# A change to a kernel

A Trainium2 kernel in Tile for eight cores. Each change is traced through the code before it is run; then its result is given, and at the end why.

## The inputs

From the reference program:

~~~python
D_MODEL = 1024
BATCH = 1
SEQ = 512
DEPTH = 2
N_META = 16
BLOCK = 128
WINDOW = 128
ATT_HEADS = 8
ATT_KV_HEADS = 2
HEAD_DIM = 64
SSM_HEADS = 16
SSM_HEAD_DIM = 64
SSM_INNER = SSM_HEADS * SSM_HEAD_DIM
SSM_GROUPS = 2
SSM_STATE = 64
SSM_CONV = 4
CONF_DIM = D_MODEL
CONF_KERNEL = 31
D_FF = 4 * D_MODEL
EPS = 1e-6
LN_EPS = 1e-5
Q_W = ATT_HEADS * HEAD_DIM
KV_W = ATT_KV_HEADS * HEAD_DIM
BC_W = SSM_GROUPS * SSM_STATE
XBC_W = SSM_INNER + 2 * BC_W
S_Q = Q_W
S_K = S_Q + KV_W
S_V = S_K + KV_W
S_Z = S_V + SSM_INNER
S_XBC = S_Z + XBC_W
IN_W = S_XBC + SSM_HEADS
MIX_W = Q_W + SSM_INNER
N_EVEN = (DEPTH + 1) // 2
N_ODD = DEPTH // 2
FRONT_PAD = BLOCK - N_META
kernel_name = "hybrid_swa_ssd_conformer_trunk"
~~~

The reference program's inputs, by name, type and shape, before any split over the cores:

~~~text
x: bfloat16 [1, 512, 1024]
meta_tokens: bfloat16 [16, 1024]
mix_norm_even: bfloat16 [1, 1024]
w_in: bfloat16 [1, 1024, 3088]
ssm_conv_w: bfloat16 [1, 4, 1280]
ssm_conv_b: bfloat16 [1, 1280]
dt_bias: bfloat16 [1, 16]
a_log: bfloat16 [1, 16]
d_skip: bfloat16 [1, 16]
ssm_norm_w: bfloat16 [1, 1024]
q_norm: bfloat16 [1, 64]
k_norm: bfloat16 [1, 64]
sinks: bfloat16 [1, 8]
w_out: bfloat16 [1, 1536, 1024]
mix_norm_odd: bfloat16 [1, 1024]
pw1_w: bfloat16 [1, 1024, 2048]
pw1_b: bfloat16 [1, 2048]
dw_w: bfloat16 [1, 31, 1024]
dw_b: bfloat16 [1, 1024]
ln_g: bfloat16 [1, 1024]
ln_b: bfloat16 [1, 1024]
pw2_w: bfloat16 [1, 1024, 1024]
pw2_b: bfloat16 [1, 1024]
mlp_norm: bfloat16 [2, 1024]
w_up: bfloat16 [2, 1024, 4096]
w_down: bfloat16 [2, 4096, 1024]
~~~

## The kernel

This version passes the check below.

~~~python
import numpy as np
import ml_dtypes
import concourse.bass as bass
from concourse import mybir
BF = mybir.dt.bfloat16
F32 = mybir.dt.float32
AF = mybir.ActivationFunctionType
OP = mybir.AluOpType
AX = mybir.AxisListType
EPS = 1e-6
LN_EPS = 1e-5
NEG = -1e30
ALL = ("core_a", "core_b", "hbm")
G8 = [list(range(8))]
def input_shard_spec():
    return {
        "dt_bias": (None, ALL),
        "a_log": (None, ALL),
        "d_skip": (None, ALL),
        "sinks": (None, ALL),
        "ssm_norm_w": (None, ALL),
        "w_out": (None, None, ALL),
        "mix_norm_odd": (None, ALL),
        "dw_w": (None, None, ALL),
        "dw_b": (None, ALL),
        "ln_g": (None, ALL),
        "ln_b": (None, ALL),
        "pw2_w": (None, None, ALL),
        "pw2_b": (None, ALL),
        "mlp_norm": (None, ALL),
        "w_up": (None, None, ALL),
        "w_down": (None, ALL, None),
    }
C_ID, C_TRI, C_ONE, C_BLK, C_SEL, C_DIST = 0, 128, 256, 384, 512, 768
D_M1, D_CUR, D_PREV, D_M2, D_M0 = 0, 17, 145, 273, 290
D_TC, D_TP, D_TM = 435, 563, 691
D_END = 963
C_END = C_DIST + D_END
BIG = 1e30
def _consts():
    c = np.zeros((128, C_END), np.float32)
    p = np.arange(128)[:, None]
    f = np.arange(128)[None, :]
    c[:, C_ID:C_ID + 128] = p == f
    c[:, C_TRI:C_TRI + 128] = p <= f
    c[:, C_ONE:C_ONE + 128] = 1.0
    c[:, C_BLK:C_BLK + 128] = np.where((p // 64) == (f // 64), 1.0 / 64, 0)
    c[0:4, C_SEL:C_SEL + 128] = 1.0
    c[4:8, C_SEL + 128:C_SEL + 256] = 1.0
    d = np.zeros((128, D_END), np.float32)
    j16 = np.arange(16)[None, :]
    cur = np.where(p >= f, p - f, BIG)
    prev = np.where(f > p, p + 128 - f, BIG)
    m0 = np.where(p >= j16, np.minimum(p - j16, 128), BIG)
    m1 = np.minimum(p + 16 - j16, 128)
    d[:, D_M1:D_M1 + 16] = m1
    d[:, D_CUR:D_CUR + 128] = cur
    d[:, D_PREV:D_PREV + 128] = prev
    d[:, D_M2:D_M2 + 16] = 128
    d[:, D_M0:D_M0 + 16] = m0
    d[:, D_TC - 128:D_TC] = cur.T
    d[:, D_TC:D_TC + 128] = cur.T
    d[:, D_TP:D_TP + 128] = prev.T
    d[0:16, D_TM:D_TM + 16] = m0[0:16].T
    d[0:16, D_TM + 16:D_TM + 144] = m1.T
    d[0:16, D_TM + 144:D_TM + 272] = 128
    c[:, C_DIST:C_END] = d
    return c.astype(ml_dtypes.bfloat16)
R_CWX, R_CWB, R_CBX, R_CBB, R_SN, R_QK, R_GO, R_GM = 0, 4, 8, 9, 10, 11, 12, 13
R_BA, R_BG, R_DWB, R_LNG, R_LNB, R_P2B, R_DW = 15, 16, 17, 18, 19, 20, 21
DBG = False
class Half:
    pass
def kernel(tc, ins, outs):
    nc = tc.nc
    out = outs[0]
    V, S, T, P, D = nc.vector, nc.scalar, nc.tensor, nc.gpsimd, nc.sync
    ctab = nc.inline_tensor(_consts(), name="ctab")
    ptab = nc.inline_tensor(
        np.stack([[-(2.0 ** -(h + 1)), 0.0] for h in range(8)]).astype(np.float32), name="ptab")
    pid_s = nc.sync.partition_id()
    pid_a = nc.scalar.partition_id()
    pid_p = nc.gpsimd.partition_id()
    def grp(pid):
        return pid // 4
    from contextlib import ExitStack
    with ExitStack() as es:
        W = es.enter_context(tc.sbuf_pool(name="wts", bufs=1))
        K = es.enter_context(tc.sbuf_pool(name="keep", bufs=1))
        X = es.enter_context(tc.sbuf_pool(name="tmp", bufs=2))
        RX = es.enter_context(tc.sbuf_pool(name="rx", bufs=3))
        PM = es.enter_context(tc.psum_pool(name="pm", bufs=3))
        PA = es.enter_context(tc.psum_pool(name="pa", bufs=2))
        PS = es.enter_context(tc.psum_pool(name="ps", bufs=2))
        PT = es.enter_context(tc.psum_pool(name="pt", bufs=1))
        def dbg(name, ap, shape, dt):
            if DBG:
                t = nc.dram_tensor("dbg_" + name, list(shape), dt)
                nc.sync.dma_start(out=t[tuple(slice(None) for _ in shape)], in_=ap)
        def after(later, earlier, sync=False):
            cls = mybir.DependencyClass.Sync if sync else mybir.DependencyClass.NoSync
            tc.add_manual_dep(later.ins, earlier.ins.name, mybir.DependencyInfo(cls, mybir.DependencyReason.DATA), reason="order")
        xt = K.tile([80, 1024], BF, name="xt")
        x2 = ins["x"][0]
        D.dma_start(out=xt[0:32, :], in_=x2[bass.ds(pid_s * 32, 32), :])
        D.dma_start(out=xt[32:64, :], in_=x2[bass.ds(pid_s * 32 + 256, 32), :])
        S.dma_start(out=xt[64:80, :], in_=ins["meta_tokens"][:, :])
        ct = W.tile([128, C_END], BF, name="ct")
        S.dma_start(out=ct[:, 0:128], in_=ctab[:, 0:128])
        gT = K.tile([128, 8], BF, name="gT")
        S.dma_start(out=gT[:], in_=ins["mix_norm_even"][0].rearrange("(k p) -> p k", p=128))
        ident, tri = ct[:, C_ID:C_ID + 128], ct[:, C_TRI:C_TRI + 128]
        ones, blk64 = ct[:, C_ONE:C_ONE + 128], ct[:, C_BLK:C_BLK + 128]
        ec = K.tile([128, 4], F32, name="ec")
        V.memset(ec[:, 0:2], EPS)
        V.memset(ec[:, 2:3], LN_EPS)
        V.memset(ec[:, 3:4], 43.0)
        c43 = ec[:, 3:4]
        S.add_instruction(mybir.InstLoadActFuncSet(act_func_set_id=6, name=nc.get_next_instruction_name(), engine=S.engine))
        def power(o, i, scale, p, bias=None):
            S.activation(o, i, AF.Ln, scale=scale, bias=ec[0:i.shape[0], 0:1] if bias is None else bias)
            return S.activation(o, o, AF.Exp, scale=p)
        win = W.tile([128, 8, 578], BF, name="win")
        wi = ins["w_in"][0].rearrange("(k p) c -> p k c", p=128)
        g_s = grp(pid_s)
        offs = [(0, 768 + pid_s * 128, 128), (128, 1792 + pid_s * 128, 128), (256, 2816 + g_s * 64, 64),
                (320, 2944 + g_s * 64, 64), (384, pid_s * 64, 64), (448, 512 + g_s * 64, 64),
                (512, 640 + g_s * 64, 64), (576, 3072 + pid_s * 2, 2)]
        def load_win(idx, gate=None):
            for o, src, w in [offs[i] for i in idx]:
                d = D.dma_start(out=win[:, :, o:o + w], in_=wi[:, :, bass.ds(src, w)])
                if gate is not None:
                    after(d, gate, sync=True)
        load_win((4, 5, 6, 7))
        junk = K.tile([80, 1024], BF, name="junk")
        ssx = K.tile([80, 4], F32, name="ssx")
        S.activation(junk[:, 0:560], xt[:, 0:560], AF.Square, accum_out=ssx[:, 0:1])
        V.scalar_tensor_tensor(junk[:, 560:], xt[:, 560:], 1.0, xt[:, 560:], OP.mult, OP.mult, accum_out=ssx[:, 1:2])
        V.tensor_scalar(ssx[:, 2:3], ssx[:, 1:2], 1.0 / 1024, EPS, OP.mult, OP.add)
        power(ssx[:, 3:4], ssx[:, 0:1], 1.0 / 1024, -0.5, bias=ssx[:, 2:3])
        dgx = K.tile([80, 2, 80], BF, name="dgx")
        V.tensor_scalar(dgx[:, 0, :], ident[0:80, 0:80], ssx[:, 3:4], None, OP.mult)
        V.scalar_tensor_tensor(dgx[:, 1, :], ident[0:80, 0:80], ssx[:, 3:4], dgx[:, 0, :], OP.mult, OP.subtract)
        up = [PM.tile([128, 4, 80], F32, name="up", tag="mm") for _ in range(2)]
        for k in range(8):
            for lo in range(2):
                T.matmul(up[k // 4][:, k % 4, :], lhsT=xt[:, k * 128:(k + 1) * 128], rhs=dgx[:, lo, :], start=lo == 0, stop=lo == 1)
        fl = [K.tile([128, 8, 32], BF, name=f"fl{i}") for i in range(2)]
        uT = [K.tile([128, 8, 272], BF, name="uTA", tag="partA"), K.tile([128, 8, 256], BF, name="uTB", tag="partB")]
        def gain_k(j, n):
            return gT[:, 4 * j:4 * j + 4].unsqueeze(2).to_broadcast([128, 4, n])
        for i in range(2):
            for j in range(2):
                v_up = V.tensor_tensor(fl[i][:, 4 * j:4 * j + 4, :], up[j][:, :, 32 * i:32 * i + 32], gain_k(j, 32), OP.mult)
        for j in range(2):
            V.tensor_tensor(uT[0][:, 4 * j:4 * j + 4, 0:16], up[j][:, :, 64:80], gain_k(j, 16), OP.mult)
        def ag(stream, dst, src, pattern="R p f -> S p R f", kind="repeat"):
            with tc.collective(replica_groups=G8, shared_outs=[dst], sems=1, stream=stream) as cc:
                (recv,) = cc.sems
                inc = cc.remote_dma_broadcast_einops(dst, src, remote_sem=recv, **{kind: pattern})
                cc.wait_inc(recv, inc, acquire=[dst])
        def rs(stream, dst, src):
            with tc.collective(replica_groups=G8, shared_outs=[dst], shared_ins=[src], sems=1, stream=stream) as cc:
                (recv,) = cc.sems
                inc = cc.remote_dma_broadcast_einops(dst, src, remote_sem=recv, reduce="R p S f -> S p f", op=OP.add)
                cc.wait_inc(recv, inc, acquire=[dst], acquire_for_writing=[src])
        H = []
        for i in range(2):
            h = Half()
            h.i = i
            h.s = "AB"[i]
            h.nt = (272, 256)[i]
            h.t0 = (0, 272)[i]
            h.blk = [[(0, 16), (16, 128), (144, 128)], [(0, 128), (128, 128)]][i]
            h.b0 = (0, 3)[i]
            H.append(h)
        dA = uT[0][:, :, 16:272].rearrange("p k (r j) -> p k r j", r=8)
        dB = uT[1][:, :, :].rearrange("p k (r j) -> p k r j", r=8)
        ag("A", dA, fl[0][:], "R p k j -> S p k R j")
        ag("B", dB, fl[1][:], "R p k j -> S p k R j")
        prm = K.tile([64, 128], BF, name="prm")
        g_a = grp(pid_a)
        cw = ins["ssm_conv_w"][0]
        cb = ins["ssm_conv_b"]
        sp = K.tile([128, 8], BF, name="sp")
        tb = K.tile([128, 2], F32, name="tb")
        g_p = grp(pid_p)
        P.dma_start(out=sp[:, 0:2], in_=ins["dt_bias"][0:1, :].to_broadcast([128, 2]))
        P.dma_start(out=sp[:, 2:4], in_=ins["a_log"][0:1, :].to_broadcast([128, 2]))
        S.dma_start(out=ct[:, 128:], in_=ctab[:, 128:])
        S.dma_start(out=prm[R_CWX:R_CWX + 4, :], in_=cw[:, bass.ds(pid_a * 128, 128)])
        S.dma_start(out=prm[R_CWB:R_CWB + 4, 0:64], in_=cw[:, bass.ds(g_a * 64 + 1024, 64)])
        S.dma_start(out=prm[R_CWB:R_CWB + 4, 64:128], in_=cw[:, bass.ds(g_a * 64 + 1152, 64)])
        small = [
            (prm[R_QK:R_QK + 1, 0:64], ins["q_norm"][:, :]),
            (prm[R_QK:R_QK + 1, 64:128], ins["k_norm"][:, :]),
            (prm[R_CBX:R_CBX + 1, :], cb[:, bass.ds(pid_p * 128, 128)]),
            (prm[R_CBB:R_CBB + 1, 0:64], cb[:, bass.ds(g_p * 64 + 1024, 64)]),
            (prm[R_CBB:R_CBB + 1, 64:128], cb[:, bass.ds(g_p * 64 + 1152, 64)]),
            (prm[R_SN:R_SN + 1, :], ins["ssm_norm_w"][:, :]),
            (prm[R_GO:R_GO + 1, :], ins["mix_norm_odd"][:, :]),
            (prm[R_GM:R_GM + 2, :], ins["mlp_norm"][:, :]),
            (sp[:, 4:5], ins["sinks"][0:1, :].to_broadcast([128, 1])),
            (tb[:], ptab[bass.ds(pid_p, 1), :].to_broadcast([128, 2])),
            (sp[0:64, 5:6], ins["d_skip"][0:1, 0:1].to_broadcast([64, 1])),
            (sp[64:128, 5:6], ins["d_skip"][0:1, 1:2].to_broadcast([64, 1])),
        ]
        load_win((2, 3, 1, 0), v_up)
        for o, src in small:
            P.dma_start(out=o, in_=src)
        xr = K.tile([128, 4, 128], BF, name="xr")
        xm = K.tile([16, 128], BF, name="xm")
        prm_late = [
            (R_BA, 1, ins["pw1_b"][:, bass.ds(pid_s * 128, 128)]),
            (R_BG, 1, ins["pw1_b"][:, bass.ds(pid_s * 128 + 1024, 128)]),
            (R_DWB, 1, ins["dw_b"][:, :]), (R_LNG, 1, ins["ln_g"][:, :]), (R_LNB, 1, ins["ln_b"][:, :]),
            (R_P2B, 1, ins["pw2_b"][:, :]),
        ]
        prm2 = K.tile([64, 128], BF, name="prm2")
        woa = W.tile([64, 8, 128], BF, name="woa")
        wos = W.tile([128, 8, 128], BF, name="wos")
        wup = [W.tile([128, 8, 512], BF, name=f"wup{i}") for i in range(2)]
        wdn = [W.tile([128, 4, 1024], BF, name=f"wdn{i}") for i in range(2)]
        wp1 = W.tile([128, 8, 256], BF, name="wp1")
        wp2 = W.tile([128, 8, 128], BF, name="wp2")
        p1 = ins["pw1_w"][0].rearrange("(k p) c -> p k c", p=128)
        def late_loads(gate):
            L = []
            L.append(D.dma_start(out=xr[:], in_=x2[:, bass.ds(pid_s * 128, 128)].rearrange("(b p) d -> p b d", p=128)))
            L.append(D.dma_start(out=xm[:], in_=ins["meta_tokens"][:, bass.ds(pid_s * 128, 128)]))
            L.append(D.dma_start(out=woa[:], in_=ins["w_out"][0, 0:512, :].rearrange("(r p) d -> p r d", p=64)))
            L.append(D.dma_start(out=wos[:], in_=ins["w_out"][0, 512:1536, :].rearrange("(r p) d -> p r d", p=128)))
            def load_mlp(i):
                for j in range(2):
                    L.append(D.dma_start(out=wup[i][:, 4 * j:4 * j + 4, :], in_=ins["w_up"][i, j * 512:j * 512 + 512, :].rearrange("(k p) f -> p k f", p=128)))
                for j in range(2):
                    L.append(D.dma_start(out=wdn[i][:, 2 * j:2 * j + 2, :], in_=ins["w_down"][i, j * 256:j * 256 + 256, :].rearrange("(m p) f -> p m f", p=128)))
            load_mlp(0)
            L.append(D.dma_start(out=prm2[R_DW - R_BA:R_DW - R_BA + 31, :], in_=ins["dw_w"][0]))
            for r, n, src in prm_late:
                L.append(D.dma_start(out=prm2[r - R_BA:r - R_BA + n, :], in_=src))
            L.append(D.dma_start(out=wp1[:, :, 0:128], in_=p1[:, :, bass.ds(pid_s * 128, 128)]))
            L.append(D.dma_start(out=wp1[:, :, 128:256], in_=p1[:, :, bass.ds(pid_s * 128 + 1024, 128)]))
            L.append(D.dma_start(out=wp2[:], in_=ins["pw2_w"][0].rearrange("(k p) d -> p k d", p=128)))
            load_mlp(1)
            for d in L:
                after(d, gate, sync=True)
        spf = K.tile([128, 8], F32, name="spf")
        after(V.tensor_copy(spf[:, 0:4], sp[:, 0:4]), v_up)
        na = K.tile([128, 2], F32, name="na")
        S.activation(na[:], spf[:, 2:4], AF.Exp)
        V.tensor_scalar(na[:], na[:], -1.0, None, OP.mult)
        pp = PT.tile([128, 64], BF, name="pp", tag="pt")
        T.transpose(pp[:, 0:15], prm[0:15, :], ident[0:15, 0:15])
        pc = K.tile([128, 24], F32, name="pc")
        after(V.tensor_copy(pc[:, 0:15], pp[:, 0:15]), v_up)
        def col(r):
            return pc[:, r:r + 1]
        V.tensor_scalar(pc[0:64, R_QK:R_QK + 1], pc[0:64, R_QK:R_QK + 1], 0.125, None, OP.mult)
        nb_ = K.tile([128, 2], F32, name="nb_")
        V.tensor_scalar(nb_[:], pc[:, R_CBX:R_CBX + 2], 43.0, None, OP.add)
        cdx = K.tile([128, 9, 128], BF, name="cdx")
        for i in (4, 5, 6, 7, 0, 1, 2, 3):
            V.tensor_scalar(cdx[:, i, :], ident, col(R_CWX + i), None, OP.mult)
        after(V.tensor_copy(spf[:, 4:6], sp[:, 4:6]), v_up)
        bias = K.tile([128, D_END], BF, name="bias")
        V.tensor_scalar(bias[:], ct[:, C_DIST:C_END], tb[:, 0:1], None, OP.mult)
        for o in (D_M1, D_M2, D_M0):
            V.tensor_copy(bias[:, o + 16:o + 17], sp[:, 4:5])
        sk = K.tile([32, 1], F32, name="sk")
        V.tensor_tensor(sk[:], spf[0:32, 4:5], ident[0:32, 16:17], OP.mult)
        V.tensor_scalar(bias[0:32, D_TM:D_TM + 272], bias[0:32, D_TM:D_TM + 272], sk[:], None, OP.add)
        V.tensor_scalar(cdx[:, 8, :], ident, spf[:, 5:6], None, OP.mult)
        xraw = K.tile([128, 3 + 528], BF, name="xraw")
        braw = K.tile([128, 3 + 528], BF, name="braw")
        V.memset(xraw[:, 0:3], 0.0)
        V.memset(braw[:, 0:3], 0.0)
        kT = K.tile([64, 528], BF, name="kT")
        kM = K.tile([64, 17], BF, name="kM")
        V.memset(kM[:, 16:17], 0.0)
        vt = K.tile([128, 5, 128], BF, name="vt")
        P.memset(vt[:, :, 64:128], 1.0)
        P.memset(vt[0:32, 0, 0:64], 0.0)
        st = K.tile([64, 128], F32, name="st")
        def residual():
            hp = PM.tile([128, 528], BF, name="hp", tag="mm")
            T.transpose(hp[:, 0:16], xm[:], ident[0:16, 0:16])
            for b in range(4):
                T.transpose(hp[:, 16 + b * 128:144 + b * 128], xr[:, b, :], ident)
            for h in H:
                h.h = K.tile([128, h.nt], F32, name=f"h0{h.s}")
                S.copy(h.h[:], hp[:, h.t0:h.t0 + h.nt])
        def sigmoid_of(z, bias43, scale, n, nm, on_act=True):
            e = X.tile([128, 272], F32, name="e" + nm, tag="th")[:, 0:n]
            S.activation(e, z, AF.Relu, bias=bias43, scale=scale)
            S.activation(e, e, AF.Exp, bias=c43, scale=-1.0)
            if on_act:
                S.activation(e, e, AF.Ln, bias=1.0)
                S.activation(e, e, AF.Exp, scale=-1.0)
            else:
                V.tensor_scalar(e, e, 1.0, None, OP.add)
                V.reciprocal(e, e)
            return e
        def silu_from(ps, outs_, n, bias43, fbias, nm):
            e = sigmoid_of(ps, bias43, 1.0, n, nm)
            for o, (p0, p1_) in outs_:
                if fbias is None:
                    V.tensor_tensor(o, ps[p0:p1_], e[p0:p1_], OP.mult)
                else:
                    V.scalar_tensor_tensor(o, ps[p0:p1_], fbias[p0:p1_], e[p0:p1_], OP.add, OP.mult)
        def stage_proj(h):
            nt, u, s = h.nt, uT[h.i], h.s
            nb = len(h.blk)
            def proj(o):
                ps = PM.tile([128, 272], F32, name="mm", tag="mm")
                for k in range(8):
                    T.matmul(ps[:, 0:nt], lhsT=win[:, k, o:o + 128], rhs=u[:, k, :], start=k == 0, stop=k == 7)
                return ps[:, 0:nt]
            ps = proj(384)
            sq = X.tile([128, 272], BF, name="sq", tag="sq")
            S.activation(sq[:, 0:nt], ps, AF.Square)
            ms = PA.tile([128, 512], F32, name="at", tag="at")[:, 0:nt]
            T.matmul(ms, lhsT=blk64, rhs=sq[:, 0:nt], start=True, stop=True)
            rq = X.tile([128, 272], F32, name="rq", tag="rq")
            power(rq[:, 0:nt], ms, 1.0, -0.5)
            h.qT = K.tile([64, 272], BF, name="qT" + s)
            V.scalar_tensor_tensor(h.qT[:, 0:nt], ps[0:64], pc[0:64, R_QK:R_QK + 1], rq[0:64, 0:nt], OP.mult, OP.mult)
            V.scalar_tensor_tensor(kT[:, h.t0:h.t0 + nt], ps[64:128], pc[64:128, R_QK:R_QK + 1], rq[64:128, 0:nt], OP.mult, OP.mult)
            if h.i == 0:
                V.tensor_copy(kM[:, 0:16], kT[:, 0:16])
            h.dt = K.tile([128, 3, 2], F32, name="dt" + s)
            h.ahl = K.tile([128, 3, 4], BF, name="ahl" + s)
            if h.i == 0:
                V.memset(h.dt[:, 0, :], 0.0)
            pv = PS.tile([128, 512], F32, name="sd", tag="sd")[:, 0:66 * nb].rearrange("p (b f) -> p b f", b=nb)
            for c, (o, L) in enumerate(h.blk):
                for k in range(8):
                    T.matmul(pv[0:L, c, :], lhsT=u[:, k, o:o + L], rhs=win[:, k, 512:578], start=k == 0, stop=k == 7)
            if h.i == 0:
                S.copy(vt[0:16, 0, 0:64], pv[0:16, 0, 0:64])
                V.tensor_tensor(h.dt[0:16, 0, :], pv[0:16, 0, 64:66], spf[0:16, 0:2], OP.add)
            S.copy(vt[:, h.b0 + nb - 2:h.b0 + nb, 0:64], pv[:, nb - 2:nb, 0:64])
            V.tensor_tensor(h.dt[:, nb - 2:nb, :], pv[:, nb - 2:nb, 64:66], spf[:, 0:2].unsqueeze(1).to_broadcast([128, 2, 2]), OP.add)
            d = h.dt[:, 0:nb, :]
            e1 = X.tile([128, 3, 2], F32, name="e1", tag="e1")[:, 0:nb, :]
            S.activation(e1, d, AF.Abs)
            S.activation(e1, e1, AF.Exp, scale=-1.0)
            S.activation(e1, e1, AF.Ln, bias=1.0)
            V.scalar_tensor_tensor(d, d, 0.0, e1, OP.max, OP.add)
            ad = X.tile([128, 3, 2], F32, name="ad", tag="ad")[:, 0:nb, :]
            V.tensor_tensor(ad, d, na[:].unsqueeze(1).to_broadcast([128, nb, 2]), OP.mult)
            V.tensor_copy(h.ahl[:, 0:nb, 0:2], ad)
            V.tensor_tensor(h.ahl[:, 0:nb, 2:4], ad, h.ahl[:, 0:nb, 0:2], OP.subtract)
            ps = proj(256)
            h.gate = S.copy(braw[:, 3 + h.t0:3 + h.t0 + nt], ps)
            ps = proj(128)
            V.tensor_copy(xraw[:, 3 + h.t0:3 + h.t0 + nt], ps)
            h.Bt = K.tile([64, 272], BF, name="Bt" + s)
            h.Ct = K.tile([64, 272], BF, name="Ct" + s)
            h.xs = K.tile([128, 272], BF, name="xs" + s)
            ps = PM.tile([128, 272], F32, name="mm", tag="mm")[:, 0:nt]
            for k in range(4):
                T.matmul(ps, lhsT=cdx[:, 4 + k, :], rhs=braw[:, h.t0 + k:h.t0 + k + nt], start=k == 0, stop=k == 3)
            silu_from(ps, [(h.Bt[:, 0:nt], (0, 64)), (h.Ct[:, 0:nt], (64, 128))], nt, nb_[:, 1:2], col(R_CBB), "b")
            ps = PM.tile([128, 272], F32, name="mm", tag="mm")[:, 0:nt]
            for k in range(4):
                T.matmul(ps, lhsT=cdx[:, k, :], rhs=xraw[:, h.t0 + k:h.t0 + k + nt], start=k == 0, stop=k == 3)
            silu_from(ps, [(h.xs[:, 0:nt], (0, 128))], nt, nb_[:, 0:1], col(R_CBX), "x")
            ps = proj(0)
            h.sz = K.tile([128, 272], F32, name="sz" + s)
            silu_from(ps, [(h.sz[:, 0:nt], (0, 128))], nt, c43, None, "z")
        def stage_att(h):
            s, nt = h.s, h.nt
            nb = len(h.blk)
            nm = K.tile([128, 3], BF, name="nm" + s)
            for c, (o, L) in enumerate(h.blk):
                b = h.b0 + c
                q = h.qT[:, o:o + L]
                kc = kT[:, h.t0 + o:h.t0 + o + L]
                if b == 0:
                    pieces, bo = [(kM[:], 17)], D_M0
                elif b == 1:
                    pieces, bo = [(kM[:], 17), (kc, 128)], D_M1
                else:
                    pieces, bo = [(kc, 128), (kT[:, h.t0 + o - 128:h.t0 + o], 128), (kM[:], 17)], D_CUR
                n = sum(x[1] for x in pieces)
                sc = PA.tile([128, 512], F32, name="at", tag="at")
                T.matmul(sc[0:L, 0:n], lhsT=ident[0:L, 0:L], rhs=bias[0:L, bo:bo + n], start=True, stop=True)
                f = 0
                for kk, m in pieces:
                    T.matmul(sc[0:L, f:f + m], lhsT=q, rhs=kk, start=False, stop=True, skip_group_check=True)
                    f += m
                V.tensor_reduce(nm[0:L, c:c + 1], sc[0:L, 0:n], AX.X, OP.max, negate=True)
            sm = PA.tile([128, 512], F32, name="at", tag="at")
            if h.i == 0:
                T.matmul(sm[0:17, 0:nt], lhsT=ident[0:17, 0:17], rhs=bias[0:17, D_TM:D_TM + 272], start=True, stop=True)
            else:
                T.matmul(sm[0:17, 0:nt].rearrange("p (c f) -> p c f", c=2), lhsT=ident[0:17, 0:17],
                         rhs=bias[0:17, D_TM + 144:D_TM + 272].unsqueeze(1).to_broadcast([17, 2, 128]), start=True, stop=True)
            T.matmul(sm[0:17, 0:nt], lhsT=kM[:], rhs=h.qT[:, 0:nt], start=False, stop=True, skip_group_check=True)
            slots = []
            for c, (o, L) in enumerate(h.blk):
                if h.b0 + c >= 1:
                    slots.append((c, o, 0))
                if h.b0 + c >= 2:
                    slots.append((c, o, 1))
            ns = len(slots)
            sT = PA.tile([128, 512], F32, name="at", tag="at")
            if h.i == 0:
                T.matmul(sT[:, 0:384], lhsT=ident, rhs=bias[:, D_TC - 128:D_TC + 256], start=True, stop=True)
            else:
                T.matmul(sT[:, 0:512].rearrange("p (c f) -> p c f", c=2), lhsT=ident,
                         rhs=bias[:, D_TC:D_TC + 256].unsqueeze(1).to_broadcast([128, 2, 256]), start=True, stop=True)
            for i, (c, o, p) in enumerate(slots):
                k0 = h.t0 + o - 128 * p
                T.matmul(sT[:, i * 128:i * 128 + 128], lhsT=kT[:, k0:k0 + 128], rhs=h.qT[:, o:o + 128],
                         start=False, stop=True, skip_group_check=True)
            f = 0
            for c, (o, L) in enumerate(h.blk):
                npc = min(h.b0 + c, 2)
                T.matmul(sm[0:17, o:o + L], lhsT=nm[0:L, c:c + 1].to_broadcast([L, 17]), rhs=ident[0:L, 0:L],
                         start=False, stop=True, skip_group_check=True)
                if npc:
                    T.matmul(sT[:, f:f + 128 * npc].rearrange("p (c f) -> p c f", c=npc), lhsT=nm[:, c:c + 1].to_broadcast([128, 128]),
                             rhs=ident.unsqueeze(1).to_broadcast([128, npc, 128]), start=False, stop=True, skip_group_check=True)
                    f += 128 * npc
            pT = X.tile([128, 512], BF, name="pT", tag="pT")
            pM = X.tile([32, 272], BF, name="pM", tag="pM")
            S.activation(pM[0:17, 0:nt], sm[0:17, 0:nt], AF.Exp)
            S.activation(pT[:, 0:128 * ns], sT[:, 0:128 * ns], AF.Exp)
            ov = PA.tile([128, 512], F32, name="at", tag="at")
            T.matmul(ov[:, 0:nt], lhsT=vt[0:17, 0, :], rhs=pM[0:17, 0:nt], start=True, stop=True)
            for i, (c, o, p) in enumerate(slots):
                T.matmul(ov[:, o:o + 128], lhsT=vt[:, h.b0 + c - p, :], rhs=pT[:, i * 128:i * 128 + 128],
                         start=False, stop=True, skip_group_check=True)
            rr = X.tile([64, 272], F32, name="rr", tag="rr")
            V.reciprocal(rr[:, 0:nt], ov[64:128, 0:nt])
            h.att = K.tile([64, 272], BF, name="att" + s)
            V.tensor_tensor(h.att[:, 0:nt], ov[0:64, 0:nt], rr[:, 0:nt], OP.mult)
            h.rxa = K.tile([64, 8, h.nt], BF, name="rxa" + s)
            ag(s, h.rxa[:], h.att[:, 0:nt])
            dbg("att" + s, h.att[:, 0:nt], [64, nt], BF)
            dbg("q" + s, h.qT[:, 0:nt], [64, nt], BF)
        def stage_ssd(h):
            s, nt = h.s, h.nt
            y = PM.tile([128, 272], F32, name="mm", tag="mm")
            T.matmul(y[:, 0:nt], lhsT=cdx[:, 8, :], rhs=h.xs[:, 0:nt], start=True, stop=True)
            groups = [[0], [1, 2]] if h.i == 0 else [[0, 1]]
            for g in groups:
                nc_ = len(g)
                L = h.blk[g[0]][1]
                o0 = h.blk[g[0]][0]
                c0 = g[0]
                first = h.i == 0 and c0 == 0
                bc = PS.tile([128, 512], F32, name="sd", tag="sd")[:, 0:nc_ * 2 * L].rearrange("p (c h l) -> p c h l", c=nc_, h=2)
                for i in range(nc_):
                    for hd in range(2):
                        for lo in range(2):
                            T.matmul(bc[:, i, hd, :], lhsT=h.ahl[0:L, c0 + i, 2 * lo + hd:2 * lo + hd + 1].to_broadcast([L, 128]),
                                     rhs=tri[0:L, 0:L], start=lo == 0, stop=lo == 1)
                cbp = PS.tile([128, 512], F32, name="sd", tag="sd")
                for lo in range(2):
                    T.matmul(cbp[0:L, 256:256 + 2 * nc_].rearrange("p (c h) -> p c h", c=nc_), lhsT=tri[0:L, 0:L],
                             rhs=h.ahl[0:L, c0:c0 + nc_, 2 * lo:2 * lo + 2], start=lo == 0, stop=lo == 1)
                nac = X.tile([128, 4], F32, name="nac", tag="nac")
                V.tensor_scalar(nac[0:L, 0:2 * nc_], cbp[0:L, 256:256 + 2 * nc_], -1.0, None, OP.mult)
                E = X.tile([128, 2, 2, 128], F32, name="E", tag="E")[:, 0:nc_, :, 0:L]
                for i in range(nc_):
                    for hd in range(2):
                        V.tensor_scalar(E[0:L, i, hd, :], bc[0:L, i, hd, :], nac[0:L, 2 * i + hd:2 * i + hd + 1], 0.0, OP.add, OP.min)
                S.activation(E[0:L], E[0:L], AF.Exp)
                Ec = X.tile([64, 2, 2, 128], F32, name="Ec", tag="Ec")[:, 0:nc_, :, 0:L]
                S.activation(Ec, bc[0:64], AF.Exp)
                for i in range(nc_):
                    o = o0 + i * L
                    T.matmul(cbp[0:L, i * 128:i * 128 + L], lhsT=h.Bt[:, o:o + L], rhs=h.Ct[:, o:o + L], start=True, stop=True)
                cbm = X.tile([128, 2, 128], F32, name="cbm", tag="cbm")[:, 0:nc_, 0:L]
                V.tensor_tensor(cbm[0:L], cbp[0:L, 0:256].rearrange("p (c l) -> p c l", c=2)[:, 0:nc_, 0:L],
                                tri[0:L, 0:L].unsqueeze(1).to_broadcast([L, nc_, L]), OP.mult)
                Wt = X.tile([128, 2, 2, 128], BF, name="Wt", tag="Wt")[:, 0:nc_, :, 0:L]
                V.tensor_tensor(Wt[0:L], E[0:L], cbm[0:L].unsqueeze(2).to_broadcast([L, nc_, 2, L]), OP.mult)
                tp = PS.tile([128, 2, 256], BF, name="sd", tag="sd")
                for i in range(nc_):
                    o = o0 + i * L
                    T.transpose(tp[0:L, i, 0:128], h.xs[:, o:o + L], ident)
                    T.transpose(tp[0:L, i, 128:192], h.Bt[:, o:o + L], ident[0:64, 0:64])
                xdt = X.tile([128, 2, 2, 64], BF, name="xdt", tag="xdt")[:, 0:nc_]
                dtb = h.dt[0:L, c0:c0 + nc_, :].unsqueeze(3).to_broadcast([L, nc_, 2, 64])
                V.tensor_tensor(xdt[0:L], tp[0:L, 0:nc_, 0:128].rearrange("p c (h d) -> p c h d", h=2), dtb, OP.mult)
                Bk = X.tile([128, 2, 64], BF, name="Bk", tag="Bk")[:, 0:nc_]
                S.copy(Bk[0:L], tp[0:L, 0:nc_, 128:192])
                xw = X.tile([128, 2, 2, 64], BF, name="xw", tag="xw")[:, 0:nc_]
                V.tensor_tensor(xw[0:L], xdt[0:L], E[0:L, :, :, L - 1:L].to_broadcast([L, nc_, 2, 64]), OP.mult)
                if not first:
                    CE = X.tile([64, 2, 2, 128], BF, name="CE", tag="CE")[:, 0:nc_, :, 0:L]
                    V.tensor_tensor(CE, Ec, h.Ct[:, o0:o0 + nc_ * L].rearrange("p (c l) -> p c l", c=nc_).unsqueeze(2).to_broadcast([64, nc_, 2, L]), OP.mult)
                sp_ = PS.tile([128, 512], F32, name="sd", tag="sd")
                for i in range(nc_):
                    T.matmul(sp_[0:64, i * 128:i * 128 + 128], lhsT=Bk[0:L, i, :], rhs=xw[0:L, i].rearrange("p h d -> p (h d)"), start=True, stop=True)
                for i in range(nc_):
                    o = o0 + i * L
                    for hd in range(2):
                        pr = slice(hd * 64, hd * 64 + 64)
                        T.matmul(y[pr, o:o + L], lhsT=xdt[0:L, i, hd, :], rhs=Wt[0:L, i, hd, :], start=False, stop=True, skip_group_check=True)
                for i in range(nc_):
                    o = o0 + i * L
                    if not first:
                        for hd in range(2):
                            pr = slice(hd * 64, hd * 64 + 64)
                            T.matmul(y[pr, o:o + L], lhsT=self_sb[0][:, pr], rhs=CE[:, i, hd, :], start=False, stop=True, skip_group_check=True)
                    if first:
                        V.tensor_copy(st[:], sp_[0:64, 0:128])
                    else:
                        for hd in range(2):
                            pr = slice(hd * 64, hd * 64 + 64)
                            V.scalar_tensor_tensor(st[:, pr], st[:, pr], Ec[:, i, hd, L - 1:L], sp_[0:64, i * 128 + hd * 64:i * 128 + hd * 64 + 64], OP.mult, OP.add)
                    if not (h.i == 1 and i == nc_ - 1):
                        sb = X.tile([64, 128], BF, name="sb", tag="sb")
                        V.tensor_copy(sb[:], st[:])
                        self_sb[0] = sb
            yz = K.tile([128, 272], F32, name="yz" + s)
            V.tensor_tensor(yz[:, 0:nt], y[:, 0:nt], h.sz[:, 0:nt], OP.mult)
            h.mx = K.tile([128, 272], BF, name="mx" + s)
            S.mul(h.mx[:, 0:nt], yz[:, 0:nt], col(R_SN))
            h.rxs = RX.tile([128, 8, nt], BF, name="rxs" + s, tag="rx" + s)
            ag(s, h.rxs[:], h.mx[:, 0:nt])
            h.ry = ssq_rows(h, yz[:, 0:nt], nt, "y" + s)
            dbg("ssm" + s, h.mx[:, 0:nt], [128, nt], BF)
        self_sb = [None]
        def ssq_rows(h, src, n, nm):
            sq = X.tile([128, 272], BF, name="sq", tag="sq")
            S.activation(sq[:, 0:n], src, AF.Square)
            ps = PT.tile([128, 512], F32, name="pt", tag="pt")
            T.matmul(ps[0:1, 0:n], lhsT=ones[:, 0:1], rhs=sq[:, 0:n], start=True, stop=True)
            pay = K.tile([1, n], BF, name="py" + nm)
            rx = K.tile([8, n], BF, name="ry" + nm)
            S.copy(pay[:], ps[0:1, 0:n])
            ag(h.s, rx[:], pay[:], "R p f -> S (R p) f")
            return rx
        def row_power(rx, n, lhsT, scale, p, tag):
            ps = PT.tile([128, 512], F32, name="pt", tag="pt")
            T.matmul(ps[:, 0:n], lhsT=lhsT, rhs=rx[:, 0:n], start=True, stop=True)
            rb = X.tile([128, 272], F32, name=tag, tag=tag)
            power(rb[:, 0:n], ps[:, 0:n], scale, p)
            return rb
        def send_h(h, gain, blk, nm):
            n = blk[-1][0] + blk[-1][1]
            pay = K.tile([128, n], BF, name="ph" + nm)
            V.tensor_scalar(pay[:], h.h[:], gain, None, OP.mult)
            h.rx = RX.tile([128, 8, n], BF, name="rh" + nm, tag="rx" + h.s)
            ag(h.s, h.rx[:], pay[:])
            h.rq = ssq_rows(h, h.h[:], n, nm)
        def stage_wout(h):
            nt = h.nt
            sel = [ct[0:8, C_SEL + 128 * g:C_SEL + 128 * g + 128] for g in range(2)]
            pa = PM.tile([128, 272], F32, name="mm", tag="mm")[:, 0:nt]
            for r in range(8):
                T.matmul(pa, lhsT=woa[:, r, :], rhs=h.rxa[:, r, :], start=r == 0, stop=r == 7)
            V.tensor_tensor(h.h[:], h.h[:], pa, OP.add)
            ts = []
            for g in range(2):
                rb = row_power(h.ry, nt, sel[g], 1.0 / 512, -0.5, f"rb{g}")
                ps = PM.tile([128, 272], F32, name="mm", tag="mm")[:, 0:nt]
                for r in range(4):
                    T.matmul(ps, lhsT=wos[:, 4 * g + r, :], rhs=h.rxs[:, 4 * g + r, :], start=r == 0, stop=r == 3)
                V.tensor_tensor(rb[:, 0:nt], rb[:, 0:nt], ps, OP.mult)
                V.tensor_tensor(h.h[:], h.h[:], rb[:, 0:nt], OP.add)
        def stage_mlp(h, layer, blk, nm):
            n = blk[-1][0] + blk[-1][1]
            a = X.tile([128, 4, 272], BF, name="a", tag="a")
            for m in range(4):
                ps = PM.tile([128, 272], F32, name="mm", tag="mm")[:, 0:n]
                for k in range(8):
                    T.matmul(ps, lhsT=wup[layer][:, k, m * 128:(m + 1) * 128], rhs=h.rx[:, k, :], start=k == 0, stop=k == 7)
                rl = X.tile([128, 272], F32, name="rl", tag="rl")
                if m % 2 == 0:
                    S.activation(rl[:, 0:n], ps, AF.Relu)
                    S.activation(a[:, m, 0:n], rl[:, 0:n], AF.Square)
                else:
                    V.tensor_scalar(rl[:, 0:n], ps, 0.0, None, OP.max)
                    V.tensor_tensor(a[:, m, 0:n], rl[:, 0:n], rl[:, 0:n], OP.mult)
            part = K.tile([128, 8, n], BF, name="part" + nm, tag="part" + h.s)
            for d in range(8):
                ps = PM.tile([128, 272], F32, name="mm", tag="mm")[:, 0:n]
                for m in range(4):
                    T.matmul(ps, lhsT=wdn[layer][:, m, d * 128:(d + 1) * 128], rhs=a[:, m, 0:n], start=m == 0, stop=m == 3)
                if d % 2 == 0:
                    S.copy(part[:, d, :], ps)
                else:
                    V.tensor_copy(part[:, d, :], ps)
            rbs = row_power(h.rq, n, ones[0:8, :], 1.0 / 1024, -1.0, "rb0")
            red = K.tile([128, n], BF, name="red" + nm)
            rs(h.s, red[:], part[:])
            t = X.tile([128, 272], F32, name="t", tag="t")
            V.tensor_tensor(t[:, 0:n], red[:], rbs[:, 0:n], OP.mult)
            hn = K.tile([128, n], F32, name="hm" + nm)
            V.tensor_tensor(hn[:], h.h[:], t[:, 0:n], OP.add)
            h.h = hn
        for h in H:
            stage_proj(h)
            if h.i == 0:
                late_loads(h.gate)
            stage_att(h)
            stage_ssd(h)
        residual()
        pp2 = PT.tile([128, 64], BF, name="pp2", tag="pt")
        T.transpose(pp2[:, 0:37], prm2[0:37, :], ident[0:37, 0:37])
        pc2 = K.tile([128, 40], F32, name="pc2")
        V.tensor_copy(pc2[:, 0:37], pp2[:, 0:37])
        def col2(r):
            return pc2[:, r - R_BA:r - R_BA + 1]
        half = K.tile([128, 4], F32, name="half")
        V.tensor_scalar(half[:, 0:1], col2(R_BG), 43.0, None, OP.add)
        V.tensor_scalar(half[:, 2:3], col2(R_LNB), 43.0, None, OP.add)
        dwd = K.tile([128, 31, 128], BF, name="dwd")
        for k in range(31):
            V.tensor_scalar(dwd[:, k, :], ident, col2(R_DW + k), None, OP.mult)
        gl = K.tile([128, 30 + 528], BF, name="gl")
        V.memset(gl[:, 0:30], 0.0)
        B2 = [(0, 128), (128, 128)]
        onef = K.tile([8, 128], F32, name="onef")
        V.memset(onef[:], 1.0)
        for h in H:
            stage_wout(h)
            dbg("h1" + h.s, h.h[:], [128, h.nt], F32)
            send_h(h, col(R_GM), h.blk, "1" + h.s)
        for h in H:
            stage_mlp(h, 0, h.blk, "1" + h.s)
            dbg("h2" + h.s, h.h[:], [128, h.nt], F32)
            send_h(h, col(R_GO), h.blk, "2" + h.s)
        def stage_conf1(h):
            n = h.nt
            rbs = row_power(h.rq, n, ones[0:8, :], 1.0 / 1024, -0.5, "rb0")
            pg = PM.tile([128, 272], F32, name="mm", tag="mm")[:, 0:n]
            for k in range(8):
                T.matmul(pg, lhsT=wp1[:, k, 128:256], rhs=h.rx[:, k, :], start=k == 0, stop=k == 7)
            pa = PM.tile([128, 272], F32, name="mm", tag="mm")[:, 0:n]
            for k in range(8):
                T.matmul(pa, lhsT=wp1[:, k, 0:128], rhs=h.rx[:, k, :], start=k == 0, stop=k == 7)
            gg = X.tile([128, 272], F32, name="gg", tag="gg")[:, 0:n]
            V.tensor_tensor(gg, pg, rbs[:, 0:n], OP.mult)
            th = sigmoid_of(gg, half[:, 0:1], 1.0, n, "g")
            aa = X.tile([128, 272], F32, name="aa", tag="aa")[:, 0:n]
            V.tensor_tensor(aa, pa, rbs[:, 0:n], OP.mult)
            V.scalar_tensor_tensor(gl[:, 30 + h.t0:30 + h.t0 + n], aa, col2(R_BA), th, OP.add, OP.mult)
            ps = PM.tile([128, 272], F32, name="mm", tag="mm")[:, 0:256]
            t1 = (16, 272)[h.i]
            for k in range(31):
                T.matmul(ps, lhsT=dwd[:, k, :], rhs=gl[:, t1 + k:t1 + k + 256], start=k == 0, stop=k == 30)
            h.c = K.tile([128, 256], BF, name="c" + h.s)
            S.activation(h.c[:], ps, AF.Identity, bias=col2(R_DWB))
            sq = X.tile([128, 272], BF, name="sq", tag="sq")
            S.activation(sq[:, 0:256], h.c[:], AF.Square)
            pst = PT.tile([128, 512], F32, name="pt", tag="pt")
            T.matmul(pst[0:1, 0:256], lhsT=ones[:, 0:1], rhs=h.c[:], start=True, stop=True)
            T.matmul(pst[0:1, 256:512], lhsT=ones[:, 0:1], rhs=sq[:, 0:256], start=True, stop=True)
            pay = X.tile([1, 512], F32, name="pl" + h.s, tag="E")
            rx = X.tile([8, 512], F32, name="rl" + h.s, tag="Ec")
            S.copy(pay[:], pst[0:1, :])
            ag(h.s, rx[:], pay[:], "R p f -> S (R p) f")
            pm = PA.tile([128, 512], F32, name="at", tag="at")
            T.matmul(pm[:], lhsT=onef[:], rhs=rx[:], start=True, stop=True)
            mean = X.tile([128, 272], F32, name="rb0", tag="rb0")[:, 0:256]
            V.tensor_scalar(mean, pm[:, 0:256], 1.0 / 1024, None, OP.mult)
            m2 = X.tile([128, 272], F32, name="rb1", tag="rb1")[:, 0:256]
            S.activation(m2, pm[:, 0:256], AF.Square, scale=1.0 / 1024)
            V.scalar_tensor_tensor(m2, pm[:, 256:512], 1.0 / 1024, m2, OP.mult, OP.subtract)
            V.tensor_scalar(m2, m2, 0.0, None, OP.max)
            power(m2, m2, 1.0, -0.5, bias=ec[:, 2:3])
            t = X.tile([128, 272], F32, name="gg", tag="gg")[:, 0:256]
            V.tensor_tensor(t, h.c[:], mean, OP.subtract)
            V.tensor_tensor(t, t, m2, OP.mult)
            th = sigmoid_of(t, half[:, 2:3], col2(R_LNG), 256, "l")
            V.tensor_scalar(t, t, col2(R_LNG), col2(R_LNB), OP.mult, OP.add)
            sv = K.tile([128, 256], BF, name="sv" + h.s)
            V.tensor_tensor(sv[:], t, th, OP.mult)
            h.rxc = RX.tile([128, 8, 256], BF, name="rxc" + h.s, tag="rx" + h.s)
            ag(h.s, h.rxc[:], sv[:], "R p f -> S p R f")
        def stage_conf2(h):
            ps = PM.tile([128, 272], F32, name="mm", tag="mm")[:, 0:256]
            for r in range(8):
                T.matmul(ps, lhsT=wp2[:, r, :], rhs=h.rxc[:, r, :], start=r == 0, stop=r == 7)
            o = 16 if h.i == 0 else 0
            hn = K.tile([128, 256], F32, name="hc" + h.s)
            V.scalar_tensor_tensor(hn[:], ps, col2(R_P2B), h.h[:, o:o + 256], OP.add, OP.add)
            h.h = hn
        for h in H:
            stage_conf1(h)
        for h in H:
            stage_conf2(h)
            dbg("h3" + h.s, h.h[:], [128, 256], F32)
            send_h(h, pc[:, R_GM + 1:R_GM + 2], B2, "3" + h.s)
        for h in H:
            stage_mlp(h, 1, B2, "3" + h.s)
            hb16 = K.tile([128, 256], BF, name="hf" + h.s)
            S.copy(hb16[:], h.h[:])
            tp = PA.tile([128, 2, 128], BF, name="at", tag="at")
            for b in range(2):
                T.transpose(tp[:, b, :], hb16[:, b * 128:(b + 1) * 128], ident)
            fo = K.tile([128, 2, 128], BF, name="fo" + h.s)
            V.tensor_copy(fo[:], tp[:])
            ro = RX.tile([128, 2, 8, 128], BF, name="ro" + h.s, tag="rx" + h.s)
            ag(h.s, ro[:], fo[:], "R p b j -> S p b R j")
            t0 = h.i * 256
            D.dma_start(out=out[0, t0:t0 + 256, :].rearrange("(b p) d -> p b d", p=128), in_=ro[:].rearrange("p b r j -> p b (r j)"))
~~~

## The check

Each version is built for the chip and then run in the instruction-level simulator with its race detector on. The run must end, and the outputs must be finite and agree with the reference within bounds. A version can fail by a data race, a semaphore race, a deadlock, NaN or inf, wrong values, a read of memory that it has not written, or a refusal by the build. The simulator fills memory that was never written with NaN and refuses most reads of bytes that still belong to an earlier tile. Tile gives a tile its slot at its first write; tiles of one tag take their slots in the order in which the code first writes them, while other ready work may be reordered; a deadlock over slots is found when the kernel is built.

## Change 1, to the kernel above

~~~diff
--- before.py
+++ after.py
@@ -228,6 +228,9 @@
             L = []
             L.append(D.dma_start(out=xr[:], in_=x2[:, bass.ds(pid_s * 128, 128)].rearrange("(b p) d -> p b d", p=128)))
             L.append(D.dma_start(out=xm[:], in_=ins["meta_tokens"][:, bass.ds(pid_s * 128, 128)]))
+            L.append(D.dma_start(out=prm2[R_DW - R_BA:R_DW - R_BA + 31, :], in_=ins["dw_w"][0]))
+            for r, n, src in prm_late:
+                L.append(D.dma_start(out=prm2[r - R_BA:r - R_BA + n, :], in_=src))
             L.append(D.dma_start(out=woa[:], in_=ins["w_out"][0, 0:512, :].rearrange("(r p) d -> p r d", p=64)))
             L.append(D.dma_start(out=wos[:], in_=ins["w_out"][0, 512:1536, :].rearrange("(r p) d -> p r d", p=128)))
             def load_mlp(i):
@@ -236,9 +239,6 @@
                 for j in range(2):
                     L.append(D.dma_start(out=wdn[i][:, 2 * j:2 * j + 2, :], in_=ins["w_down"][i, j * 256:j * 256 + 256, :].rearrange("(m p) f -> p m f", p=128)))
             load_mlp(0)
-            L.append(D.dma_start(out=prm2[R_DW - R_BA:R_DW - R_BA + 31, :], in_=ins["dw_w"][0]))
-            for r, n, src in prm_late:
-                L.append(D.dma_start(out=prm2[r - R_BA:r - R_BA + n, :], in_=src))
             L.append(D.dma_start(out=wp1[:, :, 0:128], in_=p1[:, :, bass.ds(pid_s * 128, 128)]))
             L.append(D.dma_start(out=wp1[:, :, 128:256], in_=p1[:, :, bass.ds(pid_s * 128 + 1024, 128)]))
             L.append(D.dma_start(out=wp2[:], in_=ins["pw2_w"][0].rearrange("(k p) d -> p k d", p=128)))
@@ -565,11 +565,14 @@
                     T.matmul(ps, lhsT=wos[:, 4 * g + r, :], rhs=h.rxs[:, 4 * g + r, :], start=r == 0, stop=r == 3)
                 V.tensor_tensor(rb[:, 0:nt], rb[:, 0:nt], ps, OP.mult)
                 V.tensor_tensor(h.h[:], h.h[:], rb[:, 0:nt], OP.add)
-        def stage_mlp(h, layer, blk, nm):
-            n = blk[-1][0] + blk[-1][1]
+        def psum_mm(i):
+            pool, tag = ((PM, "mm"), (PS, "sd"))[i % 2]
+            return pool.tile([128, 512], F32, name=tag, tag=tag)
+        def stage_up(h, layer, n):
             a = X.tile([128, 4, 272], BF, name="a", tag="a")
+            h.a = a
             for m in range(4):
-                ps = PM.tile([128, 272], F32, name="mm", tag="mm")[:, 0:n]
+                ps = psum_mm(m)[:, 0:n]
                 for k in range(8):
                     T.matmul(ps, lhsT=wup[layer][:, k, m * 128:(m + 1) * 128], rhs=h.rx[:, k, :], start=k == 0, stop=k == 7)
                 rl = X.tile([128, 272], F32, name="rl", tag="rl")
@@ -579,30 +582,27 @@
                 else:
                     V.tensor_scalar(rl[:, 0:n], ps, 0.0, None, OP.max)
                     V.tensor_tensor(a[:, m, 0:n], rl[:, 0:n], rl[:, 0:n], OP.mult)
+        def stage_down(h, layer, n, nm):
+            a = h.a
             part = K.tile([128, 8, n], BF, name="part" + nm, tag="part" + h.s)
             for d in range(8):
-                ps = PM.tile([128, 272], F32, name="mm", tag="mm")[:, 0:n]
+                ps = psum_mm(d)[:, 0:n]
                 for m in range(4):
                     T.matmul(ps, lhsT=wdn[layer][:, m, d * 128:(d + 1) * 128], rhs=a[:, m, 0:n], start=m == 0, stop=m == 3)
                 if d % 2 == 0:
                     S.copy(part[:, d, :], ps)
                 else:
                     V.tensor_copy(part[:, d, :], ps)
-            rbs = row_power(h.rq, n, ones[0:8, :], 1.0 / 1024, -1.0, "rb0")
-            red = K.tile([128, n], BF, name="red" + nm)
-            rs(h.s, red[:], part[:])
+            h.rbs = row_power(h.rq, n, ones[0:8, :], 1.0 / 1024, -1.0, "rb0")
+            h.red = K.tile([128, n], BF, name="red" + nm)
+            rs(h.s, h.red[:], part[:])
+        def stage_res(h, n, nm):
+            red, rbs = h.red, h.rbs
             t = X.tile([128, 272], F32, name="t", tag="t")
             V.tensor_tensor(t[:, 0:n], red[:], rbs[:, 0:n], OP.mult)
             hn = K.tile([128, n], F32, name="hm" + nm)
             V.tensor_tensor(hn[:], h.h[:], t[:, 0:n], OP.add)
             h.h = hn
-        for h in H:
-            stage_proj(h)
-            if h.i == 0:
-                late_loads(h.gate)
-            stage_att(h)
-            stage_ssd(h)
-        residual()
         pp2 = PT.tile([128, 64], BF, name="pp2", tag="pt")
         T.transpose(pp2[:, 0:37], prm2[0:37, :], ident[0:37, 0:37])
         pc2 = K.tile([128, 40], F32, name="pc2")
@@ -614,20 +614,12 @@
         V.tensor_scalar(half[:, 2:3], col2(R_LNB), 43.0, None, OP.add)
         dwd = K.tile([128, 31, 128], BF, name="dwd")
         for k in range(31):
-            V.tensor_scalar(dwd[:, k, :], ident, col2(R_DW + k), None, OP.mult)
+            P.tensor_scalar(dwd[:, k, :], ident, col2(R_DW + k), None, OP.mult)
         gl = K.tile([128, 30 + 528], BF, name="gl")
         V.memset(gl[:, 0:30], 0.0)
         B2 = [(0, 128), (128, 128)]
         onef = K.tile([8, 128], F32, name="onef")
         V.memset(onef[:], 1.0)
-        for h in H:
-            stage_wout(h)
-            dbg("h1" + h.s, h.h[:], [128, h.nt], F32)
-            send_h(h, col(R_GM), h.blk, "1" + h.s)
-        for h in H:
-            stage_mlp(h, 0, h.blk, "1" + h.s)
-            dbg("h2" + h.s, h.h[:], [128, h.nt], F32)
-            send_h(h, col(R_GO), h.blk, "2" + h.s)
         def stage_conf1(h):
             n = h.nt
             rbs = row_power(h.rq, n, ones[0:8, :], 1.0 / 1024, -0.5, "rb0")
@@ -643,6 +635,7 @@
             aa = X.tile([128, 272], F32, name="aa", tag="aa")[:, 0:n]
             V.tensor_tensor(aa, pa, rbs[:, 0:n], OP.mult)
             V.scalar_tensor_tensor(gl[:, 30 + h.t0:30 + h.t0 + n], aa, col2(R_BA), th, OP.add, OP.mult)
+        def stage_conv(h):
             ps = PM.tile([128, 272], F32, name="mm", tag="mm")[:, 0:256]
             t1 = (16, 272)[h.i]
             for k in range(31):
@@ -658,6 +651,9 @@
             rx = X.tile([8, 512], F32, name="rl" + h.s, tag="Ec")
             S.copy(pay[:], pst[0:1, :])
             ag(h.s, rx[:], pay[:], "R p f -> S (R p) f")
+            h.rxl = rx
+        def stage_ln(h):
+            rx = h.rxl
             pm = PA.tile([128, 512], F32, name="at", tag="at")
             T.matmul(pm[:], lhsT=onef[:], rhs=rx[:], start=True, stop=True)
             mean = X.tile([128, 272], F32, name="rb0", tag="rb0")[:, 0:256]
@@ -684,14 +680,7 @@
             hn = K.tile([128, 256], F32, name="hc" + h.s)
             V.scalar_tensor_tensor(hn[:], ps, col2(R_P2B), h.h[:, o:o + 256], OP.add, OP.add)
             h.h = hn
-        for h in H:
-            stage_conf1(h)
-        for h in H:
-            stage_conf2(h)
-            dbg("h3" + h.s, h.h[:], [128, 256], F32)
-            send_h(h, pc[:, R_GM + 1:R_GM + 2], B2, "3" + h.s)
-        for h in H:
-            stage_mlp(h, 1, B2, "3" + h.s)
+        def stage_out(h):
             hb16 = K.tile([128, 256], BF, name="hf" + h.s)
             S.copy(hb16[:], h.h[:])
             tp = PA.tile([128, 2, 128], BF, name="at", tag="at")
@@ -703,3 +692,52 @@
             ag(h.s, ro[:], fo[:], "R p b j -> S p b R j")
             t0 = h.i * 256
             D.dma_start(out=out[0, t0:t0 + 256, :].rearrange("(b p) d -> p b d", p=128), in_=ro[:].rearrange("p b r j -> p b (r j)"))
+        def mixer(h):
+            stage_att(h)
+            stage_ssd(h)
+        def wout(h):
+            stage_wout(h)
+            dbg("h1" + h.s, h.h[:], [128, h.nt], F32)
+            send_h(h, col(R_GM), h.blk, "1" + h.s)
+        def mlp0(h):
+            stage_up(h, 0, h.nt)
+            stage_down(h, 0, h.nt, "1" + h.s)
+        def res0(h):
+            stage_res(h, h.nt, "1" + h.s)
+            dbg("h2" + h.s, h.h[:], [128, h.nt], F32)
+            send_h(h, col(R_GO), h.blk, "2" + h.s)
+        def pw2(h):
+            stage_conf2(h)
+            dbg("h3" + h.s, h.h[:], [128, 256], F32)
+            send_h(h, pc[:, R_GM + 1:R_GM + 2], B2, "3" + h.s)
+        def mlp1(h):
+            stage_up(h, 1, 256)
+            stage_down(h, 1, 256, "3" + h.s)
+        def res1(h):
+            stage_res(h, 256, "3" + h.s)
+            stage_out(h)
+        A, B = H
+        stage_proj(A)
+        late_loads(A.gate)
+        mixer(A)
+        stage_proj(B)
+        residual()
+        wout(A)
+        mixer(B)
+        mlp0(A)
+        wout(B)
+        res0(A)
+        mlp0(B)
+        stage_conf1(A)
+        res0(B)
+        stage_conv(A)
+        stage_conf1(B)
+        stage_ln(A)
+        stage_conv(B)
+        pw2(A)
+        stage_ln(B)
+        mlp1(A)
+        pw2(B)
+        res1(A)
+        mlp1(B)
+        res1(B)
~~~

### Trace

1. Hunks in order.
 - `late_loads`: the DMAs into `prm2` move ahead of `woa`, `wos` and the MLP weights.
 - `psum_mm(i)` alternates `PM`/"mm" (3 slots) with `PS`/"sd" (2 slots).
 - `stage_mlp` splits into `stage_up`, `stage_down` and `stage_res`, which carry `h.a`, `h.rbs` and `h.red`.
 - The loop with `stage_proj`, `late_loads`, `stage_att`, `stage_ssd`, and the call `residual()`, leave their place above `pp2 = PT.tile(...)`.
 - `dwd` is built by `P.tensor_scalar` instead of `V.tensor_scalar`.
 - The wout and mlp loops go.
 - `stage_conf1` splits into conf1, conv and ln, with `h.rxl` carried across.
 - The final loops become `stage_out`, wrappers, and a straight sequence of calls from `A, B = H`.

2. DMA order in `late_loads`. The destinations are rows 6 to 36 of `prm2` (`R_DW - R_BA` = 21 - 15 = 6, plus 31 = 37) and rows 0 to 5 from `prm_late`. These are the same bytes as before, and every DMA still gets `after(d, gate, sync=True)`. The move inside the function changes no row and no source. `prm2` is written only here.

3. `psum_mm`. Each tile is [128, 512] F32, 2 KiB, one bank. The "mm" slots already hold one bank each, and the "sd" slots already hold [128, 512] F32 tiles. The pools total 3 + 2 + 2 + 1 = 8 banks, unchanged. With n = 272 the slice stays within one bank. For d = 0..7 the slots alternate mm, sd, mm, sd; each tile is read by one copy and then released. No tile is held across another allocation, so no slot cycle arises here.

4. Carried tiles. `h.rbs` has tag "rb0" with 2 slots. First writes run: wout(A), mlp0(A), wout(B), mlp0(B), conf1(A), conf1(B), ln(A), ln(B), and so on.
 - wout(A)'s tile is dead before wout(B) needs its slot.
 - mlp0(A)'s tile is last read in res0(A), which is written before mlp0(B).
 - mlp0(B)'s is last read in res0(B), written before conf1(B), the tile two later.
 - mlp1(A)'s is read in res1(A), before mlp1(B).

 Each holder is finished in code order before its slot is asked for again.

5. `h.a` has tag "a" with 2 slots and is used within one wrapper call. `h.rxl` takes "Ec", and `pay` takes "E"; after the SSD stages only conv(A) and conv(B) use these, two tiles in two slots. `rxA` in `RX` has 3 slots: rxs, rh1, rh2, rxc, rh3, ro; each is read before the third one after it. `partA` has one slot, and its earlier holder, `uT[0]`, is last read in `stage_proj(A)`, before `mlp0(A)`.

6. `gl`. conv(A) reads columns 16 + k to 16 + k + 255, the last being 16 + 30 + 255 = 301. conf1(A) writes 30 to 301, and the memset writes 0 to 29. conv(B) starts at 272 and ends at 557, covered by conf1(A) and conf1(B), which are both earlier in the calls. This closes.

7. `P.tensor_scalar(dwd[:, k, :], ident, col2(R_DW + k), ...)`. The output, `ident` (in `ct`) and `pc2` all lie in SBUF, so the Trainium skill's PSUM page, which bars GpSimd from PSUM, is not offended. The scalar is a [128, 1] F32 column. Each core reads its own partitions of these operands.

8. Does `pc2` itself hold data? It comes from `V.tensor_copy(pc2[:, 0:37], pp2[:, 0:37])`, and `pp2` from `T.transpose(pp2[:, 0:37], prm2[0:37, :], ident[0:37, 0:37])`. The last two lines are not inside any function; they run while the body is being traced, immediately after the `def stage_res` block. So who has written `prm2` by then?

9. Before the change, the loop that calls `late_loads(h.gate)` at `h.i == 0` ran above these lines, so the transpose was recorded after the 7 DMAs. After the change that loop is removed, and the only call is `late_loads(A.gate)`, below `A, B = H` and `stage_proj(A)`, at the very end. `def late_loads` records nothing when defined. `prm2 = K.tile([64, 128], BF, name="prm2")` writes nothing, and no memset of `prm2` is printed.

10. Thus the transpose is the first recorded access to `prm2`. Dependencies follow the access history in code order: the transpose finds no writer to wait for, and the later DMAs become writers after a read. They cannot supply the transpose's data. Nothing else in the printed lines orders them ahead of it; `after(d, gate, sync=True)` ties them to `h.gate` only, which makes them later still. Moving the DMAs up inside `late_loads` (step 2) does not help, since the call itself comes too late.

11. The consequence is on every schedule: 37 rows of `prm2` are read unwritten. As a tile takes its slot at its first write, the read even precedes the slot. If it reached the simulator as a plain read, NaN would be in these bytes and would pass through `pc2` to `half` and `dwd`; the read of unwritten memory is met before that.

12. Other early reads: `ident` was written by the `ct` loads near the top; `onef` and `gl[:, 0:30]` are memset ahead of the stage calls. `stage_wout(A)` reads `h.h` after `residual()`, and `residual()` reads `xr`, `xm` after `late_loads`. `self_sb[0]` carries from mixer(A) to mixer(B), and only stage_ssd allocates "sb". These close.

13. Weighing. The slot reuse, PSUM banks and GpSimd operands hold. The one fault is certain: the transpose of `prm2` stands ahead of `late_loads(A.gate)`. The forecast is a failure by reading memory that was never written; a build-time refusal or deadlock over the unplaced tile is a lesser possibility.

Verdict before the run: it reads memory that it has not written, or goes out of bounds (chance of passing: 3 in 100).

### Result

The version produced NaN or inf.

~~~text
concourse.bass_interp.WorkerFailure: Worker process crashed during simulation: 1 (exit code 1), 2 (exit code 1), 3 (exit code 1), 4 (exit code 1), 5 (exit code 1), 6 (exit code 1), 7 (exit code 1), 8 (exit code 1)
Worker 1 raised bass_rust.NonfiniteError: pp2_268 has 4736 nan elements, 100%
(The other workers' errors are in this exception's `raised`, and on stderr.)
~~~

## Trying a fix

Steps 9 and 10 found this fault. The 4736 NaN elements of `pp2_268` are 37 x 128, the whole transpose of `prm2[0:37, :]`, recorded before `late_loads(A.gate)`. The transpose and its dependents `pc2`, `half` and `dwd` must follow that call.

~~~diff
--- before.py
+++ after.py
@@ -604,16 +604,6 @@
             V.tensor_tensor(hn[:], h.h[:], t[:, 0:n], OP.add)
             h.h = hn
-        pp2 = PT.tile([128, 64], BF, name="pp2", tag="pt")
-        T.transpose(pp2[:, 0:37], prm2[0:37, :], ident[0:37, 0:37])
-        pc2 = K.tile([128, 40], F32, name="pc2")
-        V.tensor_copy(pc2[:, 0:37], pp2[:, 0:37])
         def col2(r):
             return pc2[:, r - R_BA:r - R_BA + 1]
-        half = K.tile([128, 4], F32, name="half")
-        V.tensor_scalar(half[:, 0:1], col2(R_BG), 43.0, None, OP.add)
-        V.tensor_scalar(half[:, 2:3], col2(R_LNB), 43.0, None, OP.add)
-        dwd = K.tile([128, 31, 128], BF, name="dwd")
-        for k in range(31):
-            P.tensor_scalar(dwd[:, k, :], ident, col2(R_DW + k), None, OP.mult)
         gl = K.tile([128, 30 + 528], BF, name="gl")
         V.memset(gl[:, 0:30], 0.0)
@@ -723,4 +713,14 @@
         stage_proj(B)
         residual()
+        pp2 = PT.tile([128, 64], BF, name="pp2", tag="pt")
+        T.transpose(pp2[:, 0:37], prm2[0:37, :], ident[0:37, 0:37])
+        pc2 = K.tile([128, 40], F32, name="pc2")
+        V.tensor_copy(pc2[:, 0:37], pp2[:, 0:37])
+        half = K.tile([128, 4], F32, name="half")
+        V.tensor_scalar(half[:, 0:1], col2(R_BG), 43.0, None, OP.add)
+        V.tensor_scalar(half[:, 2:3], col2(R_LNB), 43.0, None, OP.add)
+        dwd = K.tile([128, 31, 128], BF, name="dwd")
+        for k in range(31):
+            P.tensor_scalar(dwd[:, k, :], ident, col2(R_DW + k), None, OP.mult)
         wout(A)
         mixer(B)
~~~

The transpose now has the seven `prm2` loads as earlier writers and waits for them. `pc2`, `half` and `dwd` are bound before `stage_conf1(A)` and `stage_conv(A)` first call on them. The single "pt" slot is asked for after `mixer(A)` has read its own tile, and `pp2` is read by one copy, so no slot cycle arises. Tile sizes stay as they were. The remaining risk is a fault in the interleaved stages or in the Pool build of `dwd` that the early NaN hid. Chance of passing: 85 in 100.

The patched version passed the check.

The pass confirms the recording order and leaves the forecast's feared second fault without support; the patched version was not run on a chip. The patch cures the fault and keeps the rest of the change. It gives up recording the `dwd` build ahead of the stage calls. Directly after `late_loads(A.gate)` is another place that the code allows. The Pool build of `dwd` passed only together with the other hunks.

## Why change 1 failed

The deciding rule is that Tile makes a read wait only for writers recorded before it. It comes from the way Tile follows a tile's accesses in code order; the body of a function is recorded when it is called. Before the change, the loop that called `late_loads(h.gate)` stood above the transpose and protected these lines.

On a chip the harm is real: `pp2` would hold whatever SBUF contained, and `pc2` passes it to `half`, `dwd` and the `col2` operands, so the convolution weights and biases would not be the parameters (not run).

The trace in hindsight. The cause was right, and steps 9 and 10 decided it. The reported form was not as forecast. Step 11 says "the read of unwritten memory is met before that"; the simulator executed the read and raised `NonfiniteError` on the transpose's output, so NaN was met first.

The same message settles the doubt in step 13: the version was built and ran, so neither a refusal nor a build-time deadlock occurred. Step 11's 37 rows, the bank total of 8, the columns up to 301 and 557, and the 7 DMAs recount correctly. The pass of the patched version agrees with step 13 that slot reuse, banks and GpSimd operands hold. No step rested on left-out lines.

To carry over. When top-level statements are regrouped among function definitions and calls, find for each statement that stays in place the call that writes its operands, and check that this call still executes earlier in the trace of the kernel body.
